# A change to a kernel

A Trainium2 kernel in raw Bass. Each change is traced through the code before it is run; then its result is given, and at the end why.

## The inputs

From the reference program:

~~~python
D_MODEL = 1024
BATCH = 1
SEQ = 1024
DEPTH = 1
DEC_BATCH = 8
DEC_SEQ = 8
PAST_LEN = 1024
PAGE_SIZE = 128
MIX_WIDTH = D_MODEL
LRU_WIDTH = MIX_WIDTH // 2
LRU_BLOCKS = 8
LRU_BLOCK = LRU_WIDTH // LRU_BLOCKS
CONV_WIDTH = 4
LRU_C = 8.0
ATTN_HEADS = 8
HEAD_DIM = (MIX_WIDTH - LRU_WIDTH) // ATTN_HEADS
KV_HEADS = 2
GROUP = ATTN_HEADS // KV_HEADS
WINDOW = 128
ROPE_THETA = 10000.0
N_MEM = 256
X_HEADS = 4
X_HEAD_DIM = D_MODEL // X_HEADS
D_FF = 2816
EPS = 1e-6
Q_WIDTH = ATTN_HEADS * HEAD_DIM
KV_WIDTH = KV_HEADS * HEAD_DIM
IN_COLS = 2 * LRU_WIDTH + Q_WIDTH + 2 * KV_WIDTH
kernel_name = 'hymba_rglru_swa_macaron_memxattn_step'
~~~

The reference program's inputs, by name, type and shape:

~~~text
x_prompt: float32 [1, 1024, 1024]
x_sample: float32 [8, 8, 1024]
mem_prompt: float32 [1, 256, 1024]
cache_mem_k: float32 [1, 8, 256, 4, 256]
cache_mem_v: float32 [1, 8, 256, 4, 256]
cache_swa_k: float32 [1, 8, 128, 2, 64]
cache_swa_v: float32 [1, 8, 128, 2, 64]
state_conv: float32 [1, 8, 3, 512]
state_lru_h: float32 [1, 8, 512]
g_ffn1: float32 [1, 1024]
w1_gate: float32 [1, 1024, 2816]
w1_up: float32 [1, 1024, 2816]
w1_down: float32 [1, 2816, 1024]
g_mix: float32 [1, 1024]
w_in: float32 [1, 1024, 1792]
conv_w: float32 [1, 4, 512]
conv_b: float32 [1, 512]
w_a: float32 [1, 8, 64, 64]
b_a: float32 [1, 512]
w_i: float32 [1, 8, 64, 64]
b_i: float32 [1, 512]
lam: float32 [1, 512]
sink: float32 [1, 8]
g_lru_out: float32 [1, 512]
g_attn_out: float32 [1, 512]
w_out: float32 [1, 1024, 1024]
g_xattn: float32 [1, 1024]
g_mem: float32 [1, 1024]
w_cq: float32 [1, 1024, 1024]
w_ck: float32 [1, 1024, 1024]
w_cv: float32 [1, 1024, 1024]
w_co: float32 [1, 1024, 1024]
g_ffn2: float32 [1, 1024]
w2_gate: float32 [1, 1024, 2816]
w2_up: float32 [1, 1024, 2816]
w2_down: float32 [1, 2816, 1024]
g_final: float32 [1024]
~~~

## The kernel

This version passes the check below. Parts that the changes do not touch are left out, as marked.

~~~python
from contextlib import ExitStack
import numpy as np
import concourse.bass as bass
from concourse import mybir
F32 = mybir.dt.float32
F32R = mybir.dt.float32r
ALU = mybir.AluOpType
ACT = mybir.ActivationFunctionType
AX_X = mybir.AxisListType.X
P = 128
D = 1024
KT = D // P
SEQ = 1024
NS, LS = 8, 8
TS = NS * LS
T = TS + SEQ
# ... lines 17 to 19 left out
LRU = 512
LT = LRU // P
HD = 64
NH = 8
WIN = 128
NB = SEQ // WIN
KVH = 2
GRP = NH // KVH
NM = 256
XH = 4
XD = D // XH
EPS = 1e-6
IN_T = (2 * LRU + NH * HD + 2 * KVH * HD) // P
NEG = -1.0e30
CH = [(0, 364), (364, 362), (726, 362)]
NC = len(CH)
HALVES = [(0, T // 2), (T // 2, T // 2)]
M_U, M_G, M_Q, M_K, M_V = 0, 4, 8, 12, 13
DOWN_BANKS = (6, 7, 0, 3, 1, 4, 2, 5)
# ... lines 39 to 45 stand in the diff
NCST = _n
SM_CP, SM_CS, SM_HP, SM_HS = 0, LT * 3, LT * 3 + LT * NS * 3, LT * 3 + LT * NS * 3 + LT
NSM = SM_HS + LT * NS
PAIR_IN, PAIR_KV, PAIR_OUT, PAIR_CQ, PAIR_CO, PAIRS = 0, 7, 15, 19, 23, 27
GROUPS = [(PAIR_IN, PAIR_KV, 0, NC), (PAIR_KV, PAIR_OUT, 7 * NC, 0), (PAIR_OUT, PAIRS, 7 * NC, NC)]
NORMS = ("ffn1", "mix", "lru", "mem", "attn", "xattn", "ffn2", "final")
_SQUARES = {"lru": 2 * LT, "mem": 1, "attn": 2 * LT}
SQ0 = {k: sum(_SQUARES.get(j, 2 * KT) for j in NORMS[:n]) for n, k in enumerate(NORMS)}
SUM0 = {k: sum(1 if j == "mem" else NC for j in NORMS[:n]) for n, k in enumerate(NORMS)}
SPLIT0 = {k: n * NC * KT for n, k in enumerate(("ffn1", "mix", "cat", "xattn", "co", "ffn2"))}
def groups_before(pair):
    return max(base + (min(pair, b) - a) * each for a, b, base, each in GROUPS if pair > a) if pair else 0
class Steps:
    def __init__(self, eng, sem, base=0):
        self.eng, self.sem, self.base, self.n = eng, sem, base, 0
    def mark(self, ins):
        self.n += 1
        ins.then_inc(self.sem, 1)
        return self.base + self.n
    def done(self, ins):
        self.eng.wait_ge(self.sem, self.mark(ins))
def build(nc, t_in, t_out):
    ctx = ExitStack()
    with ctx:
        def sem(name):
            return ctx.enter_context(nc.semaphore(name))
        START = 16512
        LIMIT = 229344
        def at(name, shape, off, dt=F32):
            size = 4 * int(np.prod(shape[1:]))
            assert off % 32 == 0 and off + size <= LIMIT, (name, off, size)
            return nc.alloc_sbuf_tensor_at(name, shape, dt, offset=off)
        ROW = 4 * T
# ... lines 79 to 83 left out
        P0 = C0 + 928 + 512 + 576
# ... lines 85 to 87 left out
        rstd = at("rstd", [P, T], RS0)
# ... lines 89 to 95 left out
        ones = at("ones", [P, P], C0 + 928)
        small = at("small", [P, NSM], C0 + 1440)
        ACC0 = P0 + 68608
        lrup = at("lrup", [P, 8, LT], ACC0 + 2 * ROW)
        acc = at("acc", [P, T], ACC0)
        sq = at("sq", [P, T], ACC0 + ROW)
# ... lines 102 to 111 left out
        mix = at("mix", [P, IN_T, T], P0)
        t_conv = at("t_conv", [P, T], P0 + IN_T * ROW)
        t_a = at("t_a", [P, T], P0 + (IN_T + 1) * ROW)
        t_b = at("t_b", [P, T], P0 + (IN_T + 2) * ROW)
        bd = at("bd", [P, LT, 2, P], P0 + M_V * ROW)
# ... lines 117 to 122 stand in the diff
            cur[0] += -(-4 * int(np.prod(shape[1:])) // 32) * 32
            assert cur[0] <= RS0, name
# ... lines 125 to 127 left out
        masks = here("masks", [P, 2, 2 * WIN])
        ident = here("ident", [P, P])
        rotm = here("rotm", [P, P])
        s_m = [here(f"s_m{s}", [P, NH, 2 * WIN]) for s in range(2)]
# ... lines 132 to 141 left out
        SA0 = P0 + IN_T * ROW
        kc_T = at("kc_T", [P, NS, WIN], SA0)
        v_c = at("v_c", [P, NS, KVH * HD], SA0 + 4096)
        qs_r = at("qs_r", [P, NS, GRP, LS], SA0 + 8192)
        ks_r = at("ks_r", [P, TS], SA0 + 9216)
        mask_s = at("mask_s", [P, WIN + LS], SA0 + 9472)
        SM0 = A0 + 2 * ROW + 2048 + 1024
# ... lines 149 to 155 stand in the diff
        xq_b = here("xq_b", [P, KT, P])
        xs_m = [here(f"xs_m{s}", [P, XH, NM]) for s in range(2)]
# ... lines 158 to 167 left out
        ps = ctx.enter_context(nc.psum_tensor("ps", [P, 8, 512], F32))
        def c_(name, j=0, n=1):
            o, w = COLS[name]
            return cst[:, o + j:o + j + n]
# ... lines 172 to 175 left out
        x_in = [sem(f"x_in{c}") for c in range(NC)]
# ... lines 177 to 181 left out
        sq_done, sq_used = sem("sq_done"), sem("sq_used")
        ssq_mm, ssq_ev = sem("ssq_mm"), sem("ssq_ev")
        rms_done, rstd_done = sem("rms_done"), sem("rstd_done")
# ... lines 185 to 188 left out
        ffn = {"ffn1": ffn_sems("ffn1"), "ffn2": ffn_sems("ffn2")}
        w_in = [sem(f"w_in{s}") for s in range(2)]
        w_split = [sem(f"w_split{s}") for s in range(2)]
        w_mm = [sem(f"w_mm{s}") for s in range(2)]
        w_pool = sem("w_pool")
        STAGES = ("in", "out", "cq", "co")
        g_ev = {k: sem(f"{k}_ev") for k in STAGES}
# ... lines 196 to 198 left out
        lru_sp = sem("lru_sp")
        lru_mm = sem("lru_mm")
        lru_ev = sem("lru_ev")
        lru_r = sem("lru_r")
        lru_th = sem("lru_th")
        lru_a = sem("lru_a")
# ... lines 205 to 211 stand in the diff
        sc_mm, sc_taken, nmax_done, exp_done, p_done = (
            sem("sc_mm"), sem("sc_taken"), sem("nmax_done"), sem("exp_done"), sem("p_done"))
        pt_mm, pt_ev = sem("pt_mm"), sem("pt_ev")
        vt_mm, vt_ev = sem("vt_mm"), sem("vt_ev")
        pv_mm, o_ev = sem("pv_mm"), sem("o_ev")
        kv_ev = sem("kv_ev")
        rot_ev, v_st, mem_mm = sem("rot_ev"), sem("v_st"), sem("mem_mm")
        swa_own = sem("swa_own")
        mem_in = sem("mem_in")
        kvc_in = sem("kvc_in")
        s_rot_mm, s_rope, s_sc_mm, s_nmax, s_exp, s_p = (
            sem("s_rot_mm"), sem("s_rope"), sem("s_sc_mm"), sem("s_nmax"), sem("s_exp"), sem("s_p"))
        s_pt_mm, s_pt_ev, s_pv_mm, s_o_ev = sem("s_pt_mm"), sem("s_pt_ev"), sem("s_pv_mm"), sem("s_o_ev")
# ... lines 225 to 237 left out
        def _(sp):
# ... lines 239 to 258 left out
            def load_pairs(a, b):
                with sp.Fori(a, b) as p:
                    for s in range(2):
                        sp.wait_ge(w_split[s], p)
                        sp.dma_start(w_raw[s][:, :, :], pair_src(s, p)).then_inc(w_in[s], 16)
# ... lines 264 to 272 stand in the diff
            sp.wait_ge(f["dn_split"], FI)
# ... lines 274 to 287 stand in the diff
            load_pairs(PAIR_KV + 1, PAIR_CO)
            sp.wait_ge(w_mm[1], groups_before(PAIR_CO))
            sp.dma_start(x_id[:, :], t_in["ident"]).then_inc(x_tab, 16)
            def load_keys(b, s):
                sp.dma_start(ck_T[s][:, :, :], t_in["ck"][b, :, :, :]).then_inc(ck_in[s], 16)
# ... lines 293 to 312 left out
        def _(pool):
# ... lines 314 to 320 left out
                steps = Steps(pool, f["pool_own"], t * 3)
# ... lines 322 to 353 left out
            def split_pairs(first, last, pair0, base):
                with pool.Fori(first, last) as p:
                    for s in range(2):
# ... lines 357 to 362 stand in the diff
            with pool.Fori(1, NB // 2) as i:
                for s in range(2):
                    pool.wait_ge(mem_mm, i * 4)
# ... lines 366 to 380 left out
        def _(pe):
# ... lines 382 to 389 left out
            def product(out, wh, wl, c, feed):
                o, n = CH[c]
                for k in range(KT):
                    if feed:
                        pe.wait_ge(act_lo_done, SPLIT0[feed] + c * KT + k + 1)
# ... lines 395 to 413 stand in the diff
            def down(f, j, t_before, by_chunk=False):
                pe.wait_ge(f["dn_split"], j + 1)
# ... lines 416 to 427 left out
            def ffn_layer(f, key, before, by_chunk=False):
                def after_gu(t):
                    def taken(c):
                        pe.wait_ge(f["gate_ev"], t * NC + c + 1)
                        pe.wait_ge(f["up_ev"], t * NC + c + 1)
                    return taken
                def after_down(j):
                    def taken(c):
                        at_ = max(DOWN_BANKS.index(c), DOWN_BANKS.index(3 + c))
                        pe.wait_ge(f["dn_ev"], j * (NC * KT) + (NC * KT - 8) + at_ + 1 + 8)
                    return taken
                before()
                gu(f, 0, 0, feed=key, norm=key)
                gu(f, 1, 1, taken=after_gu(0))
                with pe.Fori(1, FI) as i:
                    gu(f, i * 2, 0, taken=after_gu(i * 2 - 1))
                    down(f, i - 1, i * 2)
                    gu(f, i * 2 + 1, 1, taken=after_down(i - 1))
                down(f, FI - 1, FT - 1, by_chunk)
# ... lines 447 to 462 left out
            def lru_gates(ct):
# ... lines 464 to 467 left out
                for j in range(2 * NC):
                    n_ = ct * 2 * NC + j
                    o, n = CH[j % NC]
                    if n_ >= 2:
                        pe.wait_ge(lru_ev, n_ - 1)
                    pe.matmul(ps[:, 6 + n_ % 2, 0:n], bd[:, ct, j // NC, :], mix[:, M_U + ct, o:o + n],
                              start=True, stop=True).then_inc(lru_mm, 1)
            plain("in", PAIR_IN, 4, "mix", norm="mix")
            for m in range(8, IN_T):
# ... lines 477 to 486 stand in the diff
            def blk(b):
                return bass.ds(b * WIN + TS, WIN)
# ... lines 489 to 542 left out
            def block_step(b, s, more=True, rot=True):
# ... lines 544 to 551 left out
                if rot:
                    pe.wait_ge(rot_ev, b + 3)
# ... lines 554 to 564 stand in the diff
            pe.wait_ge(rot_ev, 2)
            turn_v(0)
            pe.wait_ge(memn_lo_done, 1)
            with pe.Fori(0, NB // 2 - 1) as i:
# ... lines 569 to 600 stand in the diff
                    r = slice(kv * HD, kv * HD + HD)
                    out = ps[r, 6, b * 32:(b + 1) * 32]
# ... lines 603 to 675 left out
        def _(act):
# ... lines 677 to 679 left out
            def square(key, m, src, ready):
                ready(m)
                for h, (o, n) in enumerate(HALVES):
# ... lines 683 to 692 stand in the diff
                        ready(c)
                    for k in range(KT):
                        act.activation(act_hi[:, k, o:o + n], src(k)[:, o:o + n], ACT.Copy,
                                       scale=c_(gain, k) if gain else 1.0).then_inc(act_hi_done, 1)
            def ffn_tile(f, t, s, down_done):
# ... lines 698 to 700 left out
                if down_done is not None:
                    act.wait_ge(f["dn_mm"], down_done)
# ... lines 703 to 711 stand in the diff
            def x_tile(k):
                return x[:, k, :]
# ... lines 714 to 723 stand in the diff
            rms("mix")
            for ct in range(LT):
                act.wait_ge(conv_done, ct + 1)
                act.activation(mix[:, M_U + ct, :], t_conv[:, :], ACT.Copy).then_inc(conv_back, 1)
            act.wait_ge(g_ev["in"], 6 + 8 * NC)
            act.activation(mix[:, M_G:M_G + LT, :], mix[:, M_G:M_G + LT, :], ACT.Gelu_apprx_tanh)\
               .then_inc(gate_gelu, 1)
            for ct in range(LT):
# ... lines 732 to 740 left out
                act.wait_ge(lru_ev, ct * 2 * NC + NC)
                act.activation(t_conv[:, :], t_a[:, :], ACT.Tanh, scale=lrup[:, 6, ct:ct + 1]).then_inc(lru_th, 1)
                act.activation(t_a[:, :], t_a[:, :], ACT.Exp, scale=lrup[:, 7, ct:ct + 1]).then_inc(lru_a, 1)
                act.wait_ge(lru_q, ct + 1)
                act.activation(t_conv[:, :], t_conv[:, :], ACT.Sqrt).then_inc(lru_s, 1)
# ... lines 746 to 756 stand in the diff
                for h in range(NH):
                    act.activation(s_m[s][:, h, :], s_m[s][:, h, :], ACT.Exp, bias=st8[:, 1, h:h + 1],
                                   scale=HD ** -0.5, accum_out=st8[:, 4, h:h + 1])
                act.activation(st8[:, 3, :], st8[:, 2, :], ACT.Exp).then_inc(exp_done, 1)
# ... lines 761 to 763 left out
            def block_step(b, s, more=True):
                for kv in range(KVH):
                    act.wait_ge(pt_mm, b * 2 + kv + 1)
                    act.activation(p_T[:, :, kv * GRP:(kv + 1) * GRP, :], ps[:, 4:6, :], ACT.Copy)\
                       .then_inc(pt_ev, 1)
                if more:
                    exps(b + 1, 1 - s)
                    take_v(b + 1, 1 - s)
# ... lines 772 to 774 left out
            with act.Fori(0, NB // 2 - 1) as i:
                block_step(i * 2, 0)
                block_step(i * 2 + 1, 1)
            block_step(NB - 2, 0)
            act.wait_ge(rope_done, NB)
# ... lines 780 to 788 stand in the diff
               .then_inc(stored, 16)
            act.dma_start(t_out["v_sample"][0:WIN - LS, :, :], v_c[LS:WIN, :, :]).then_inc(stored, 16)
            act.wait_ge(s_pt_ev, 1)
            act.dma_start(t_out["v_sample"][WIN - LS:WIN, :, :], vs_n[:, :, :]).then_inc(stored, 16)
# ... lines 793 to 798 left out
            act.activation(pcs_T[:, :, :], ps[:, 2, :], ACT.Copy).then_inc(s_pt_ev, 1)
            act.activation(pns_T[:, :, :], ps[0:LS, 3, :], ACT.Copy).then_inc(s_pt_ev, 1)
            def cat_tile(k):
                return mix[:, M_U + k, :] if k < LT else mix[:, M_Q + k - LT, :]
            act.wait_ge(s_o_ev, 1)
# ... lines 804 to 811 stand in the diff
                def ready(m):
                    act.wait_ge(g_ev[stage], m * NC + (6 + NC))
# ... lines 814 to 874 left out
        def _(dve):
            own = Steps(dve, dve_own)
            def take_out(out, src):
                return dve.tensor_scalar(out, src, 1.0, None, ALU.mult)
            def add_square(key, m):
                for h, (o, n) in enumerate(HALVES):
                    dve.wait_ge(sq_done, m * 2 + (SQ0[key] + h + 1))
                    if isinstance(m, int) and m == 0:
                        dve.tensor_copy(acc[:, o:o + n], sq[:, o:o + n]).then_inc(sq_used, 1)
                    else:
# ... lines 885 to 898 stand in the diff
                        then(c)
            def lo_parts(key, src, gain=None, chunks=range(NC)):
                for c in chunks:
                    o, n = CH[c]
                    for k in range(KT):
                        dve.wait_ge(act_hi_done, SPLIT0[key] + c * KT + k + 1)
                        hi = act_hi[:, k, o:o + n].bitcast(F32)
                        if gain:
                            ins = dve.scalar_tensor_tensor(out=act_lo[:, k, o:o + n], in0=src(k)[:, o:o + n],
                                                           scalar=c_(gain, k), in1=hi, op0=ALU.mult,
                                                           op1=ALU.subtract)
                        else:
                            ins = dve.tensor_tensor(act_lo[:, k, o:o + n], src(k)[:, o:o + n], hi, ALU.subtract)
                        ins.then_inc(act_lo_done, 1)
# ... lines 913 to 938 left out
            def ffn_take(f, j, m, c, n_):
                o, n = CH[c]
# ... lines 941 to 952 stand in the diff
                    for n_ in range(NC * KT):
                        ffn_take(f, i - 1, n_ // NC, n_ % NC, n_)
                    ffn_lo(f, i * 2, 0)
                    ffn_hidden(f, i * 2 + 1)
                    ffn_lo(f, i * 2 + 1, 1)
                dve.wait_ge(f["dn_ev"], (FI - 1) * NC * KT + 8)
            def x_tile(k):
                return x[:, k, :]
            def scaled_take(stage, s, p, dst):
                for c, (o, n) in enumerate(CH):
                    dve.wait_ge(w_mm[s], slot_groups(stage, p, c))
                    dve.tensor_tensor(dst[:, o:o + n], ps[:, 3 * s + c, 0:n], rstd[:, o:o + n], ALU.mult)\
                       .then_inc(g_ev[stage], 1)
# ... lines 966 to 968 left out
            dve.memset(ones[:, :], 1.0).then_inc(ones_set, 1)
            dve.wait_ge(cst_in, 16)
# ... lines 971 to 995 stand in the diff
                dve.wait_ge(ffn["ffn1"]["dn_ev"], (FI - 1) * NC * KT + 8 + (c + 1) * KT)
                if c == NC - 1:
                    dve.sem_inc(g_ev["in"], 6)
                lo_parts("mix", x_tile, "g_mix", [c])
# ... lines 1000 to 1020 left out
                own.done(dve.tensor_scalar(t_conv[:, :], u, c_("conv_w", 3 * LT + ct), c_("conv_b", ct), ALU.mult,
                                           ALU.add))
# ... lines 1023 to 1042 left out
            def lru_scan(ct):
# ... lines 1044 to 1055 left out
                dve.tensor_tensor(u, u, g, ALU.mult).then_inc(lru_y, 1)
            for ct in range(LT):
                lru_gated(ct)
# ... lines 1059 to 1083 stand in the diff
            dve.memset(k_r[1][:, :], 0.0)
            own.done(dve.memset(v_n[1][:, :], 0.0))
            own.done(dve.tensor_scalar(st8[:, 7, :], c_("sink", 0, NH), HD ** 0.5, None, ALU.mult))
            dve.sem_inc(sc_taken, 1)
            dve.sem_inc(o_ev, 1)
# ... lines 1089 to 1092 left out
            def over(ap, n, w):
                return ap.unsqueeze(1).to_broadcast([P, n, w])
            def rope_read(b):
                sin = rope_sin[:, blk(b)]
                dve.wait_ge(rot_mm, b + 1)
                dve.tensor_tensor(rot_q[:, :, :], ps[:, 6, :].rearrange("p (g w) -> p g w", g=GRP),
                                  over(sin, GRP, WIN), ALU.mult)
                dve.tensor_tensor(rot_k[:, :], ps[:, 7, 0:WIN], sin, ALU.mult).then_inc(rot_ev, 1)
            def rope(b, s, steps):
                cos = rope_cos[:, blk(b)]
                dve.tensor_tensor(q_r[:, :, :], mix[:, M_Q:M_Q + GRP, blk(b)], over(cos, GRP, WIN), ALU.mult)
                steps.done(dve.tensor_tensor(k_r[s][:, :], mix[:, M_K, blk(b)], cos, ALU.mult))
                dve.wait_ge(rot_ev, b + 1)
                dve.tensor_tensor(q_r[:, :, :], q_r[:, :, :], rot_q[:, :, :], ALU.add)
                dve.tensor_tensor(k_r[s][:, :], k_r[s][:, :], rot_k[:, :], ALU.add).then_inc(rope_done, 1)
            def add_mask(b, s, mask):
                dve.wait_ge(sc_mm, b + 1)
                dve.tensor_tensor(s_m[s][:, :, :], ps[:, 0:4, :].rearrange("p a (h w) -> p (a h) w", w=2 * WIN),
                                  over(mask, NH, 2 * WIN), ALU.add).then_inc(sc_taken, 1)
            def maxima(b, s, steps):
                dve.wait_ge(sc_taken, b + 2)
                steps.done(dve.tensor_reduce(st8[:, 0, :], s_m[s][:, :, :], AX_X, ALU.max))
                steps.done(dve.tensor_tensor(st8[:, 0, :], st8[:, 0, :], st8[:, 7, :], ALU.max))
                steps.done(dve.tensor_scalar(st8[:, 1, :], st8[:, 0, :], -(HD ** -0.5), None, ALU.mult))
                dve.tensor_tensor(st8[:, 2, :], st8[:, 1, :], c_("sink", 0, NH), ALU.add).then_inc(nmax_done, 1)
            def probabilities(b, s, steps):
                dve.wait_ge(exp_done, b + 1)
                steps.done(dve.tensor_tensor(st8[:, 5, :], st8[:, 3, :], st8[:, 4, :], ALU.add))
                steps.done(dve.reciprocal(st8[:, 6, :], st8[:, 5, :]))
                dve.tensor_tensor(s_m[s][:, :, :], s_m[s][:, :, :],
                                  st8[:, 6, :].unsqueeze(2).to_broadcast([P, NH, 2 * WIN]), ALU.mult)\
                   .then_inc(p_done, 1)
            def stage_v(b):
                if not (isinstance(b, int) and b == 0):
# ... lines 1127 to 1157 stand in the diff
            stage_v(0)
            dve.wait_ge(swa_tab, 16)
# ... lines 1160 to 1163 left out
            probabilities(0, 0, first)
            with dve.Fori(0, NB // 2 - 1) as i:
# ... lines 1166 to 1172 stand in the diff
            dve.tensor_tensor(rot_q[:, :, 0:TS], ps[:, 6, 0:256].rearrange("p (g w) -> p g w", g=GRP),
                              over(sin, GRP, TS), ALU.mult)
            dve.tensor_tensor(rot_k[:, 0:TS], ps[:, 6, 256:256 + TS], sin, ALU.mult)
            dve.tensor_tensor(q_r[:, :, 0:TS], mix[:, M_Q:M_Q + GRP, 0:TS], over(cos, GRP, TS), ALU.mult)
            own.done(dve.tensor_tensor(ks_r[:, :], mix[:, M_K, 0:TS], cos, ALU.mult))
            dve.tensor_tensor(qs_r[:, :, :, :].rearrange("p b g t -> p g b t"),
# ... lines 1179 to 1209 stand in the diff
                    for c, (o, n) in enumerate(CH):
                        dve.wait_ge(w_mm[s], slot_groups(stage, p, c))
                        dve.tensor_tensor(to[:, o:o + n], ps[:, 3 * s + c, 0:n], to[:, o:o + n], ALU.add)\
                           .then_inc(g_ev[stage], 1)
# ... lines 1214 to 1249 left out
            X_STEPS = 4
# ... lines 1251 to 1304 left out
    rot = np.zeros((P, P), np.float32)
# ... lines 1306 to 1313 left out
    masks = np.stack([start, band], axis=1)
    tok, key = (np.arange(P) % LS)[:, None], np.arange(WIN + LS)[None, :]
    mask_s = np.where((key > tok) & (key <= tok + WIN), 0.0, NEG).astype(np.float32)
    return {"cos": np.cos(ang).astype(np.float32), "sin": np.sin(ang).astype(np.float32), "rotm": rot,
            "ident": np.eye(P, dtype=np.float32), "masks": np.ascontiguousarray(masks), "mask_s": mask_s}
def kernel(**inputs):
# ... lines 1320 to 1322 left out
    def per_tile(v):
        return v.reshape(-1, P).T
# ... lines 1325 to 1328 left out
    perm = np.concatenate([np.arange(h * HD, (h + 1) * HD) for h in heads])
# ... lines 1330 to 1348 left out
        bd[r, g // 2, 0, r] = a["w_a"][0, g]
        bd[r, g // 2, 1, r] = a["w_i"][0, g]
# ... lines 1351 to 1359 stand in the diff
        "sink_s": sink_s,
        "h0": a["state_lru_h"][0].T.reshape(LT, P, NS).transpose(1, 0, 2).reshape(P, LT * NS),
# ... lines 1362 to 1377 left out
    t_in = {k: nc.dram_tensor(f"in_{k}", v.shape, F32, kind="ExternalInput").ap() for k, v in host.items()}
# ... lines 1379 to 1398 left out
~~~

## The check

Each version is built for the chip and then run in the instruction-level simulator with its race detector on. The run must end, and the outputs must be finite and agree with the reference within bounds. A version can fail by a data race, a semaphore race, a deadlock, NaN or inf, wrong values, a read of memory that it has not written, or a refusal by the build. The simulator fills memory that was never written with NaN and refuses most reads of bytes that still belong to an earlier tile.

## Change 1, to the kernel above

~~~diff
--- before.py
+++ after.py
@@ -39,7 +39,7 @@
 COLS = {}
 _n = 0
 for _name, _w in [("g_ffn1", KT), ("g_mix", KT), ("g_xattn", KT), ("g_ffn2", KT), ("g_mem", KT), ("g_final", KT),
-                  ("g_lru_out", LT), ("g_attn_out", LT), ("conv_w", 4 * LT), ("conv_b", LT), ("b_a", LT),
+                  ("g_cat", KT), ("conv_w", 4 * LT), ("conv_b", LT), ("b_a", LT),
                   ("b_i", LT), ("lam", LT), ("sink", NH), ("sink_s", 4), ("h0", LT * NS), ("hist", LT * NS * 3)]:
     COLS[_name] = (_n, _w)
     _n += _w
@@ -117,6 +117,8 @@
         mem_kT = at("mem_kT", [P, KT, NM], P0 + M_G * ROW)
         mem_v = at("mem_v", [P, 2, D], P0 + M_G * ROW + 8192)
         mem_raw = at("mem_raw", [P, KT, NM], P0 + M_G * ROW + 8192)
+        lru_rstd = at("lru_rstd", [P, T], P0 + (IN_T + 2) * ROW)
+        mem_sq = at("mem_sq", [P, KT, NM], P0 + IN_T * ROW)
         cur = [A0]
         def here(name, shape, dt=F32):
             tns = at(name, shape, cur[0], dt)
@@ -149,7 +151,7 @@
         ss_m = at("ss_m", [P, 4, WIN + LS], SM0)
         pcs_T = at("pcs_T", [P, 4, P], SM0 + 2208)
         pns_T = at("pns_T", [LS, 4, P], SM0 + 2208 + 2048)
-        vs_n = at("vs_n", [LS, NS, KVH * HD], SM0 + 8192)
+        vs_n = at("vs_n", [LS, NS, KVH * HD], ACC0)
         xq = at("xq", [P, KT, T], P0 + 33792)
         cur[0] = A0
         x_id = here("x_id", [P, P])
@@ -205,7 +207,7 @@
         lru_q = sem("lru_q")
         lru_s = sem("lru_s")
         lru_y = sem("lru_y")
-        lru_normed = sem("lru_normed")
+        lru_normed, mem_normed, attn_normed = sem("lru_normed"), sem("mem_normed"), sem("attn_normed")
         swa_tab = sem("swa_tab")
         rope_tab = sem("rope_tab")
         rot_mm, rope_done = sem("rot_mm"), sem("rope_done")
@@ -264,9 +266,9 @@
             f = ffn["ffn1"]
             sp.dma_start(cst[:, :], t_in["cst"]).then_inc(cst_in, 16)
             for c, (o, n) in enumerate(CH):
-                sp.dma_start(x[:, :, o:o + n], t_in["x"][:, :, o:o + n]).then_inc(x_in[c], 16)
                 if c == 0:
                     load_gu(f, t_in["w_ffn1"], 0, first=True)
+                sp.dma_start(x[:, :, o:o + n], t_in["x"][:, :, o:o + n]).then_inc(x_in[c], 16)
             load_ffn(f, t_in["w_ffn1"])
             sp.wait_ge(f["gu_split"], FT)
             sp.dma_start(w_raw[0][:, :, :], pair_src(0, 0)).then_inc(w_in[0], 16)
@@ -274,14 +276,15 @@
             sp.dma_start(w_raw[1][:, :, :], pair_src(1, 0)).then_inc(w_in[1], 16)
             sp.wait_ge(g_ev["in"], 6 + 3)
             sp.dma_start(bd[:, :, :, :], t_in["bd"]).then_inc(bd_in, 16)
-            load_pairs(1, PAIR_KV + 1)
+            load_pairs(1, PAIR_KV)
+            sp.wait_ge(lru_y, LT)
+            sp.dma_start(mem_raw[:, :, :], t_in["mem"]).then_inc(mem_in, 16)
+            load_pairs(PAIR_KV, PAIR_KV + 1)
             sp.wait_ge(w_mm[1], groups_before(PAIR_KV))
             for dst, src in ((rotm, "rotm"), (rope_cos, "cos"), (rope_sin, "sin"), (ident, "ident")):
                 sp.dma_start(dst[:, :], t_in[src]).then_inc(rope_tab, 16)
             sp.dma_start(masks[:, :, :], t_in["masks"]).then_inc(swa_tab, 16)
-            sp.wait_ge(lru_y, LT)
-            sp.dma_start(mem_raw[:, :, :], t_in["mem"]).then_inc(mem_in, 16)
-            sp.wait_ge(ssq_mm, SUM0["mem"] + 1)
+            sp.wait_ge(lru_normed, LT)
             sp.dma_start(kc_T[:, :, :], t_in["kc"]).then_inc(kvc_in, 16)
             sp.dma_start(v_c[:, :, :], t_in["vc"]).then_inc(kvc_in, 16)
             sp.dma_start(mask_s[:, :], t_in["mask_s"]).then_inc(kvc_in, 16)
@@ -357,6 +360,10 @@
                         pool.wait_ge(w_mm[s], p * NC + (base - pair0 * NC))
                         split_plain(s, p)
             split_pairs(1, PAIR_KV + 1, PAIR_IN, 0)
+            pool.wait_ge(rstd_done, SUM0["lru"] + NC)
+            for ct in range(LT):
+                pool.tensor_tensor(mix[:, M_U + ct, :], mix[:, M_U + ct, :], lru_rstd[:, :], ALU.mult)\
+                    .then_inc(lru_normed, 1)
             for s in range(2):
                 pool.wait_ge(mem_mm, 1 + s)
                 split_plain(s, PAIR_KV + 1)
@@ -395,19 +402,24 @@
                     ins = three(out, [(wh[:, k, :], wl[:, k, :], act_hi[:, k, o:o + n], act_lo[:, k, o:o + n])],
                                 k == 0, k == KT - 1)
                 return ins
-            def sum_squares(key, chunks, adds):
+            def sum_squares(key, chunks, adds, src=acc):
                 pe.wait_ge(sq_used, SQ0[key] + adds)
                 for c, (o, n) in enumerate(chunks):
                     if c >= 2:
                         pe.wait_ge(ssq_ev, SUM0[key] + c - 1)
-                    pe.matmul(ps[:, 6 + c % 2, 0:n], ones[:, :], acc[:, o:o + n], start=True, stop=True)\
+                    pe.matmul(ps[:, 6 + c % 2, 0:n], ones[:, :], src[:, o:o + n], start=True, stop=True)\
                       .then_inc(ssq_mm, 1)
             def gu(f, t, s, feed=None, taken=None, norm=None):
-                pe.wait_ge(f["gu_split"], t + 1)
+                if feed:
+                    pe.wait_ge(f["pool_own"], 2)
+                else:
+                    pe.wait_ge(f["gu_split"], t + 1)
                 for c, (o, n) in enumerate(CH):
                     if taken:
                         taken(c)
                     product(ps[:, c, 0:n], w_hi[s], w_lo[s], c, feed).then_inc(f["gate_mm"], 1)
+                    if feed and c == 0:
+                        pe.wait_ge(f["gu_split"], t + 1)
                     product(ps[:, 3 + c, 0:n], up_hi[s], up_lo[s], c, None).then_inc(f["up_mm"], 1)
                     if norm and c == 0:
                         sum_squares(norm, CH, 2 * KT)
@@ -477,10 +489,10 @@
                 if m < 8 + LT:
                     lru_gates(m - 8)
                 tile("in", m // 2, m % 2, m * NC)
-            pe.wait_ge(lru_ev, LT * 2 * NC)
-            sum_squares("lru", CH, 2 * LT)
-            pe.wait_ge(ssq_ev, SUM0["lru"] + NC)
-            sum_squares("mem", [(0, NM)], 1)
+                if m == IN_T - 2:
+                    sum_squares("lru", CH, 2 * LT)
+                    pe.wait_ge(ssq_ev, SUM0["lru"] + NC)
+            sum_squares("mem", [(0, NM)], 1, sq)
             pe.wait_ge(ssq_ev, SUM0["mem"] + 1)
             pe.wait_ge(g_ev["in"], 6 + 3 * IN_T)
             pe.wait_ge(rope_tab, 64)
@@ -554,11 +566,35 @@
                 else:
                     pe.wait_ge(o_ev, b + 1)
                 memory_tile(b, s, 0)
+                if not more:
+                    sample_scores()
                 weigh(b, s, 0)
                 memory_tile(b, s, 1)
                 weigh(b, s, 1).then_inc(pv_mm, 1)
                 if more:
                     turn_v(b + 1)
+            def sample_rotate():
+                pe.wait_ge(o_ev, NB)
+                pe.matmul(ps[:, 6, 0:GRP * TS], rotm[:, :], mix[:, M_Q:M_Q + GRP, 0:TS], start=True, stop=True)
+                pe.matmul(ps[:, 6, 256:256 + TS], rotm[:, :], mix[:, M_K, 0:TS], start=True, stop=True)\
+                  .then_inc(s_rot_mm, 1)
+                pe.wait_ge(pt_ev, NB * 2 - 1)
+                for b in range(NS):
+                    pe.transpose(ps[0:LS, 4 + b // 4, (b % 4) * P:(b % 4 + 1) * P],
+                                 mix[:, M_V, b * LS:(b + 1) * LS], ident[:, :]).then_inc(s_rot_mm, 1)
+                pe.wait_ge(s_pt_ev, 1)
+            def sample_scores():
+                pe.wait_ge(kvc_in, 48)
+                pe.wait_ge(s_rope, 1)
+                pe.wait_ge(sc_taken, NB + 1)
+                for b in range(NS):
+                    for kv in range(KVH):
+                        r = slice(kv * HD, kv * HD + HD)
+                        q = qs_r[r, b, :, :]
+                        out = ps[32 * (b % 4):32 * (b % 4) + 32, (b // 4) * 2 + kv, 0:WIN + LS]
+                        pe.matmul(out[:, 0:WIN], q, kc_T[r, b, :], start=True, stop=True)
+                        ins = pe.matmul(out[:, WIN:WIN + LS], q, ks_r[r, b * LS:(b + 1) * LS], start=True, stop=True)
+                ins.then_inc(s_sc_mm, 1)
             rotate(0)
             scores(0, 0)
             rotate(1)
@@ -569,32 +605,15 @@
                 block_step(i * 2, 0)
                 block_step(i * 2 + 1, 1)
             block_step(NB - 2, 0, rot=False)
+            sample_rotate()
             block_step(NB - 1, 1, more=False, rot=False)
-            pe.wait_ge(kvc_in, 48)
-            pe.wait_ge(o_ev, NB + 1)
-            pe.matmul(ps[:, 6, 0:GRP * TS], rotm[:, :], mix[:, M_Q:M_Q + GRP, 0:TS], start=True, stop=True)
-            pe.matmul(ps[:, 6, 256:256 + TS], rotm[:, :], mix[:, M_K, 0:TS], start=True, stop=True)\
-              .then_inc(s_rot_mm, 1)
-            pe.wait_ge(pt_ev, NB * 2 + 1)
-            for b in range(NS):
-                pe.transpose(ps[0:LS, 4 + b // 4, (b % 4) * P:(b % 4 + 1) * P], mix[:, M_V, b * LS:(b + 1) * LS],
-                             ident[:, :]).then_inc(s_rot_mm, 1)
-            pe.wait_ge(s_rope, 1)
-            pe.wait_ge(sc_taken, NB + 1)
-            for b in range(NS):
-                for kv in range(KVH):
-                    r = slice(kv * HD, kv * HD + HD)
-                    q = qs_r[r, b, :, :]
-                    out = ps[32 * (b % 4):32 * (b % 4) + 32, (b // 4) * 2 + kv, 0:WIN + LS]
-                    pe.matmul(out[:, 0:WIN], q, kc_T[r, b, :], start=True, stop=True)
-                    ins = pe.matmul(out[:, WIN:WIN + LS], q, ks_r[r, b * LS:(b + 1) * LS], start=True, stop=True)
-            ins.then_inc(s_sc_mm, 1)
             pe.wait_ge(s_p, 1)
             for t in range(4):
                 pe.transpose(ps[:, 2, t * P:(t + 1) * P], ss_m[:, t, 0:WIN], ident[:, :])
                 ins = pe.transpose(ps[0:LS, 3, t * P:(t + 1) * P], ss_m[:, t, WIN:WIN + LS], ident[:, :])
             ins.then_inc(s_pt_mm, 1)
             pe.wait_ge(s_pt_ev, 3)
+            pe.wait_ge(o_ev, NB + 1)
             for b in range(NS):
                 for kv in range(KVH):
                     t, j = (b // 4) * 2 + kv, b % 4
@@ -683,10 +702,10 @@
                     if not (isinstance(m, int) and m == 0):
                         act.wait_ge(sq_used, m * 2 + (SQ0[key] + h - 1))
                     act.activation(sq[:, o:o + n], src[:, o:o + n], ACT.Square).then_inc(sq_done, 1)
-            def rms(key, chunks=CH):
+            def rms(key, chunks=CH, of=rstd):
                 for c, (o, n) in enumerate(chunks):
                     act.wait_ge(ssq_ev, SUM0[key] + c + 1)
-                    act.activation(rstd[:, o:o + n], rstd[:, o:o + n], ACT.Sqrt).then_inc(rms_done, 1)
+                    act.activation(of[:, o:o + n], of[:, o:o + n], ACT.Sqrt).then_inc(rms_done, 1)
             def hi_parts(key, src, gain=None, ready=None):
                 for c, (o, n) in enumerate(CH):
                     if ready:
@@ -703,9 +722,13 @@
                 for c, (o, n) in enumerate(CH):
                     act.wait_ge(f["hid_f"], t * NC + c + 1)
                     act.activation(hid_hi[s][:, o:o + n], hid_t[:, o:o + n], ACT.Copy).then_inc(f["hid_hi"], 1)
-            def ffn_layer(f):
+            def lru_parameters():
+                act.wait_ge(lru_sp, 1)
+                act.activation(lrup[:, 2, :], lrup[:, 2, :], ACT.Exp, scale=-1.0).then_inc(lru_sp, 1)
+            def ffn_layer(f, between=lambda: None):
                 ffn_tile(f, 0, 0, None)
                 ffn_tile(f, 1, 1, None)
+                between()
                 with act.Fori(1, FI) as i:
                     ffn_tile(f, i * 2, 0, i * (NC * KT))
                     ffn_tile(f, i * 2 + 1, 1, i * (NC * KT))
@@ -714,10 +737,8 @@
             act.wait_ge(cst_in, 16)
             hi_parts("ffn1", x_tile, "g_ffn1", ready=lambda c: act.wait_ge(x_in[c], 16))
             squares("ffn1", KT, x_tile, lambda m: None)
-            act.wait_ge(lru_sp, 1)
-            act.activation(lrup[:, 2, :], lrup[:, 2, :], ACT.Exp, scale=-1.0).then_inc(lru_sp, 1)
             rms("ffn1")
-            ffn_layer(ffn["ffn1"])
+            ffn_layer(ffn["ffn1"], lru_parameters)
             hi_parts("mix", x_tile, "g_mix",
                      ready=lambda c: act.wait_ge(ffn["ffn1"]["dn_ev"], 8 + (FI - 1) * NC * KT + KT * (c + 1)))
             squares("mix", KT, x_tile, lambda m: None)
@@ -746,11 +767,12 @@
             act.wait_ge(lru_y, LT)
             act.dma_start(t_out["small"], small[:, :]).then_inc(stored, 16)
             squares("lru", LT, lambda m: mix[:, M_U + m, :], lambda m: None)
-            rms("lru")
             act.wait_ge(mem_in, 16)
-            act.activation(s_m[0][:, :, :], mem_raw[:, :, :], ACT.Square).then_inc(sq_done, 1)
-            rms("mem", [(0, NM)])
-            act.wait_ge(lru_normed, LT + KT)
+            act.activation(mem_sq[:, :, :], mem_raw[:, :, :], ACT.Square).then_inc(sq_done, 1)
+            rms("lru", of=lru_rstd)
+            rms("mem", [(0, NM)], of=acc)
+            act.wait_ge(mem_normed, 1)
+            act.wait_ge(w_mm[1], groups_before(PAIR_KV))
             act.activation(memn_hi[:, :, :], mem_raw[:, :, :], ACT.Copy).then_inc(memn_hi_done, 1)
             def exps(b, s):
                 act.wait_ge(nmax_done, b + 1)
@@ -780,9 +802,9 @@
             act.wait_ge(vt_ev, NB)
             act.dma_start(t_out["k_prompt"], k_r[1][:, :]).then_inc(stored, 16)
             act.dma_start(t_out["v_prompt"], v_n[1][:, :]).then_inc(stored, 16)
-            block_step(NB - 1, 1, more=False)
             act.wait_ge(s_rot_mm, 1 + NS)
             act.activation(vs_n[:, :, :], ps[0:LS, 4:6, :], ACT.Copy).then_inc(s_pt_ev, 1)
+            block_step(NB - 1, 1, more=False)
             act.wait_ge(s_rope, 1)
             act.dma_start(t_out["k_sample"][:, :, 0:WIN - LS], kc_T[:, :, LS:WIN]).then_inc(stored, 16)
             act.dma_start(t_out["k_sample"][:, :, WIN - LS:WIN], ks_r[:, :].rearrange("p (b t) -> p b t", b=NS))\
@@ -804,8 +826,8 @@
             act.wait_ge(stored, 16 * 7)
             squares("attn", LT, lambda m: mix[:, M_Q + m, :], lambda m: None)
             rms("attn")
-            act.wait_ge(lru_normed, 2 * LT + KT)
-            hi_parts("cat", cat_tile)
+            act.wait_ge(lru_normed, LT)
+            hi_parts("cat", cat_tile, "g_cat", ready=lambda c: act.wait_ge(attn_normed, c + 1))
             act.dma_start(t_out["mem_k"], mem_kT[:, :, :]).then_inc(stored, 16)
             act.dma_start(t_out["mem_v"], mem_v[:, :, :]).then_inc(stored, 16)
             def plain_squares(stage, key):
@@ -885,14 +907,14 @@
                         dve.wait_ge(sq_used, m * 2 + (SQ0[key] + h - 1))
                         dve.tensor_tensor(acc[:, o:o + n], acc[:, o:o + n], sq[:, o:o + n], ALU.add)\
                            .then_inc(sq_used, 1)
-            def inverse_rms(key, width, chunks=CH, then=None):
+            def inverse_rms(key, width, chunks=CH, then=None, to=rstd):
                 for c, (o, n) in enumerate(chunks):
                     dve.wait_ge(ssq_mm, SUM0[key] + c + 1)
-                    dve.tensor_scalar(rstd[:, o:o + n], ps[:, 6 + c % 2, 0:n], 1.0 / width, EPS, ALU.mult, ALU.add)\
+                    dve.tensor_scalar(to[:, o:o + n], ps[:, 6 + c % 2, 0:n], 1.0 / width, EPS, ALU.mult, ALU.add)\
                        .then_inc(ssq_ev, 1)
                 for c, (o, n) in enumerate(chunks):
                     dve.wait_ge(rms_done, SUM0[key] + c + 1)
-                    dve.reciprocal(rstd[:, o:o + n], rstd[:, o:o + n]).then_inc(rstd_done, 1)
+                    dve.reciprocal(to[:, o:o + n], to[:, o:o + n]).then_inc(rstd_done, 1)
                     if then or c == len(chunks) - 1:
                         dve.wait_ge(rstd_done, SUM0[key] + c + 1)
                     if then:
@@ -941,12 +963,13 @@
                 dve.wait_ge(f["dn_mm"], j * (NC * KT) + (n_ + 1))
                 dve.scalar_tensor_tensor(out=x[:, m, o:o + n], in0=ps[:, DOWN_BANKS[n_ % 8], 0:n], scalar=0.5,
                                          in1=x[:, m, o:o + n], op0=ALU.mult, op1=ALU.add).then_inc(f["dn_ev"], 1)
-            def ffn_layer(f, key):
+            def ffn_layer(f, key, between=lambda: None):
                 inverse_rms(key, D)
                 dve.sem_inc(f["dn_ev"], 8)
                 for t in range(2):
                     ffn_hidden(f, t)
                     ffn_lo(f, t, t)
+                between()
                 with dve.Fori(1, FI) as i:
                     ffn_hidden(f, i * 2)
                     dve.wait_ge(f["dn_ev"], i * (NC * KT) + (8 - NC * KT))
@@ -971,25 +994,26 @@
             lo_parts("ffn1", x_tile, "g_ffn1")
             for m in range(KT):
                 add_square("ffn1", m)
-            lam, neg, e, den, z, z2, ser = (c_("lam", 0, LT), lrup[:, 1, :], lrup[:, 2, :], lrup[:, 3, :],
-                                            lrup[:, 0, :], lrup[:, 4, :], lrup[:, 5, :])
-            own.done(dve.tensor_scalar(neg, lam, -1.0, None, ALU.mult))
-            dve.tensor_tensor(e, lam, neg, ALU.max).then_inc(lru_sp, 1)
-            dve.wait_ge(lru_sp, 2)
-            own.done(dve.tensor_scalar(den, e, 2.0, None, ALU.add))
-            own.done(dve.reciprocal(den, den))
-            own.done(dve.tensor_tensor(z, e, den, ALU.mult))
-            own.done(dve.tensor_tensor(z2, z, z, ALU.mult))
-            own.done(dve.tensor_scalar(ser, z2, 1.0 / 17, 1.0 / 15, ALU.mult, ALU.add))
-            for k in (13, 11, 9, 7, 5, 3, 1):
-                own.done(dve.tensor_tensor(ser, ser, z2, ALU.mult))
-                own.done(dve.tensor_scalar(ser, ser, 1.0 / k, None, ALU.add))
-            own.done(dve.tensor_tensor(ser, ser, z, ALU.mult))
-            own.done(dve.tensor_scalar(ser, ser, 16.0, None, ALU.mult))
-            own.done(dve.tensor_scalar(neg, neg, 0.0, 8.0, ALU.max, ALU.mult))
-            own.done(dve.tensor_tensor(lrup[:, 6, :], ser, neg, ALU.add))
-            own.done(dve.tensor_scalar(lrup[:, 7, :], lrup[:, 6, :], -1.0, None, ALU.mult))
-            ffn_layer(ffn["ffn1"], "ffn1")
+            def lru_parameters():
+                lam, neg, e, den, z, z2, ser = (c_("lam", 0, LT), lrup[:, 1, :], lrup[:, 2, :], lrup[:, 3, :],
+                                                lrup[:, 0, :], lrup[:, 4, :], lrup[:, 5, :])
+                own.done(dve.tensor_scalar(neg, lam, -1.0, None, ALU.mult))
+                dve.tensor_tensor(e, lam, neg, ALU.max).then_inc(lru_sp, 1)
+                dve.wait_ge(lru_sp, 2)
+                own.done(dve.tensor_scalar(den, e, 2.0, None, ALU.add))
+                own.done(dve.reciprocal(den, den))
+                own.done(dve.tensor_tensor(z, e, den, ALU.mult))
+                own.done(dve.tensor_tensor(z2, z, z, ALU.mult))
+                own.done(dve.tensor_scalar(ser, z2, 1.0 / 17, 1.0 / 15, ALU.mult, ALU.add))
+                for k in (13, 11, 9, 7, 5, 3, 1):
+                    own.done(dve.tensor_tensor(ser, ser, z2, ALU.mult))
+                    own.done(dve.tensor_scalar(ser, ser, 1.0 / k, None, ALU.add))
+                own.done(dve.tensor_tensor(ser, ser, z, ALU.mult))
+                own.done(dve.tensor_scalar(ser, ser, 16.0, None, ALU.mult))
+                own.done(dve.tensor_scalar(neg, neg, 0.0, 8.0, ALU.max, ALU.mult))
+                own.done(dve.tensor_tensor(lrup[:, 6, :], ser, neg, ALU.add))
+                own.done(dve.tensor_scalar(lrup[:, 7, :], lrup[:, 6, :], -1.0, None, ALU.mult))
+            ffn_layer(ffn["ffn1"], "ffn1", lru_parameters)
             for c in range(NC):
                 for m in range(KT):
                     ffn_take(ffn["ffn1"], FI - 1, m, c, c * KT + m)
@@ -1059,25 +1083,20 @@
                 if ct:
                     scaled_take("in", (ct - 1) % 2, (7 + ct) // 2, mix[:, 7 + ct, :])
                 lru_scan(ct)
-            for m in range(7 + LT, IN_T):
-                scaled_take("in", m % 2, m // 2, mix[:, m, :])
-            def norm_tiles(first, gain, before):
-                for ct in range(LT):
-                    tile_ = mix[:, first + ct, :]
-                    dve.scalar_tensor_tensor(out=tile_, in0=tile_, scalar=c_(gain, ct), in1=rstd[:, :], op0=ALU.mult,
-                                             op1=ALU.mult).then_inc(lru_normed, 1)
-                dve.wait_ge(lru_normed, before + LT)
+            scaled_take("in", 1, 5, mix[:, 11, :])
             for ct in range(LT):
                 add_square("lru", ct)
-            inverse_rms("lru", LRU)
-            norm_tiles(M_U, "g_lru_out", 0)
+            scaled_take("in", 0, 6, mix[:, 12, :])
+            inverse_rms("lru", LRU, to=lru_rstd)
             dve.wait_ge(sq_done, SQ0["mem"] + 1)
-            dve.tensor_reduce(acc[:, 0:NM], s_m[0][:, :, :].rearrange("p k t -> p t k"), AX_X, ALU.add)\
+            dve.tensor_reduce(sq[:, 0:NM], mem_sq[:, :, :].rearrange("p k t -> p t k"), AX_X, ALU.add)\
                .then_inc(sq_used, 1)
-            inverse_rms("mem", D, [(0, NM)])
+            inverse_rms("mem", D, [(0, NM)], to=acc)
             for k in range(KT):
-                dve.scalar_tensor_tensor(out=mem_raw[:, k, :], in0=mem_raw[:, k, :], scalar=c_("g_mem", k),
-                                         in1=rstd[:, 0:NM], op0=ALU.mult, op1=ALU.mult).then_inc(lru_normed, 1)
+                ins = dve.scalar_tensor_tensor(out=mem_raw[:, k, :], in0=mem_raw[:, k, :], scalar=c_("g_mem", k),
+                                               in1=acc[:, 0:NM], op0=ALU.mult, op1=ALU.mult)
+            ins.then_inc(mem_normed, 1)
+            scaled_take("in", 1, 6, mix[:, 13, :])
             dve.wait_ge(memn_hi_done, 1)
             dve.tensor_tensor(memn_lo[:, :, :], mem_raw[:, :, :], memn_hi[:, :, :].bitcast(F32), ALU.subtract)\
                .then_inc(memn_lo_done, 1)
@@ -1127,31 +1146,31 @@
                     dve.wait_ge(vt_mm, b)
                 take_out(v_b[:, :], mix[:, M_V, blk(b)]).then_inc(v_st, 1)
             ROPE_STEPS, SWA_STEPS = 1, 5
-            def block_step(b, s, more=True, rot=True):
-                steps = Steps(dve, swa_own, b * (ROPE_STEPS + SWA_STEPS) + (2 * ROPE_STEPS + SWA_STEPS))
-                if more:
-                    add_mask(b + 1, 1 - s, masks[:, 1, :])
-                if rot:
-                    rope_read(b + 2)
-                if more:
-                    maxima(b + 1, 1 - s, steps)
-                if rot:
-                    rope(b + 2, s, steps)
-                if more:
-                    stage_v(b + 1)
-                for j in range(2):
-                    dve.wait_ge(mem_mm, b * 2 + j + 1)
-                    if s == 0:
-                        to, src = mem_kT[:, bass.ds(b + j, 1), :].squeeze(1), ps[:, 7, 256:512]
-                    else:
-                        to, src = mem_v[:, j, bass.ds(b * P - P, 2 * P)], ps[:, 7, 256:512]
-                    take_out(to, src).then_inc(kv_ev, 1)
-                if more:
-                    probabilities(b + 1, 1 - s, steps)
-                    assert steps.n == SWA_STEPS + (ROPE_STEPS if rot else 0)
+            def take_memory(b, s, j):
+                dve.wait_ge(mem_mm, b * 2 + j + 1)
+                if s == 0:
+                    to = mem_kT[:, bass.ds(b + j, 1), :].squeeze(1)
+                else:
+                    to = mem_v[:, j, bass.ds(b * P - P, 2 * P)]
+                take_out(to, ps[:, 7, 256:512]).then_inc(kv_ev, 1)
+            def take_result(b):
                 dve.wait_ge(pv_mm, b + 1)
                 take_out(mix[:, M_Q:M_Q + GRP, blk(b)], ps[:, 6, :].rearrange("p (g w) -> p g w", g=GRP))\
                     .then_inc(o_ev, 1)
+            def block_step(b, s, rot=True):
+                steps = Steps(dve, swa_own, b * (ROPE_STEPS + SWA_STEPS) + (2 * ROPE_STEPS + SWA_STEPS))
+                add_mask(b + 1, 1 - s, masks[:, 1, :])
+                if rot:
+                    rope_read(b + 2)
+                maxima(b + 1, 1 - s, steps)
+                if rot:
+                    rope(b + 2, s, steps)
+                stage_v(b + 1)
+                for j in range(2):
+                    take_memory(b, s, j)
+                probabilities(b + 1, 1 - s, steps)
+                assert steps.n == SWA_STEPS + (ROPE_STEPS if rot else 0)
+                take_result(b)
             first = Steps(dve, swa_own, 0)
             rope_read(0)
             rope(0, 0, first)
@@ -1166,7 +1185,6 @@
                 block_step(i * 2, 0)
                 block_step(i * 2 + 1, 1)
             block_step(NB - 2, 0, rot=False)
-            block_step(NB - 1, 1, more=False, rot=False)
             own.base, own.n = own.base + own.n, 0
             dve.wait_ge(s_rot_mm, 1)
             cos, sin = rope_cos[:, 0:TS], rope_sin[:, 0:TS]
@@ -1179,31 +1197,43 @@
                               q_r[:, :, 0:TS].rearrange("p g (b t) -> p g b t", b=NS),
                               rot_q[:, :, 0:TS].rearrange("p g (b t) -> p g b t", b=NS), ALU.add)
             dve.tensor_tensor(ks_r[:, :], ks_r[:, :], rot_k[:, 0:TS], ALU.add).then_inc(s_rope, 1)
+            take_memory(NB - 1, 1, 0)
             own.done(dve.tensor_scalar(st8[:, 7, 0:4], c_("sink_s", 0, 4), HD ** 0.5, None, ALU.mult))
             dve.wait_ge(kvc_in, 48)
             dve.wait_ge(s_sc_mm, 1)
-            own.done(dve.tensor_tensor(ss_m[:, :, :], ps[:, 0:4, 0:WIN + LS], over(mask_s[:, :], 4, WIN + LS), ALU.add))
+            own.done(dve.tensor_tensor(ss_m[:, :, :], ps[:, 0:4, 0:WIN + LS], over(mask_s[:, :], 4, WIN + LS),
+                                       ALU.add))
             own.done(dve.tensor_reduce(st8[:, 0, 0:4], ss_m[:, :, :], AX_X, ALU.max))
             own.done(dve.tensor_tensor(st8[:, 0, 0:4], st8[:, 0, 0:4], st8[:, 7, 0:4], ALU.max))
             own.done(dve.tensor_scalar(st8[:, 1, 0:4], st8[:, 0, 0:4], -(HD ** -0.5), None, ALU.mult))
             dve.tensor_tensor(st8[:, 2, 0:4], st8[:, 1, 0:4], c_("sink_s", 0, 4), ALU.add).then_inc(s_nmax, 1)
+            take_memory(NB - 1, 1, 1)
             dve.wait_ge(s_exp, 1)
             own.done(dve.tensor_tensor(st8[:, 5, 0:4], st8[:, 3, 0:4], st8[:, 4, 0:4], ALU.add))
             own.done(dve.reciprocal(st8[:, 6, 0:4], st8[:, 5, 0:4]))
             dve.tensor_tensor(ss_m[:, :, :], ss_m[:, :, :],
                               st8[:, 6, 0:4].unsqueeze(2).to_broadcast([P, 4, WIN + LS]), ALU.mult).then_inc(s_p, 1)
+            take_result(NB - 1)
             dve.wait_ge(s_pv_mm, 1)
             dve.tensor_copy(mix[:, M_Q:M_Q + GRP, 0:TS].rearrange("p g (b t) -> p g b t", b=NS),
                             ps[:, 6, 0:256].rearrange("p (b g t) -> p g b t", b=NS, g=GRP)).then_inc(s_o_ev, 1)
             dve.wait_ge(stored, 16 * 7)
             for ct in range(LT):
                 add_square("attn", ct)
-            inverse_rms("attn", LRU)
-            norm_tiles(M_Q, "g_attn_out", LT + KT)
+            dve.sem_inc(g_ev["out"], 6)
             def cat_tile(k):
                 return mix[:, M_U + k, :] if k < LT else mix[:, M_Q + k - LT, :]
-            dve.sem_inc(g_ev["out"], 6)
-            lo_parts("cat", cat_tile)
+            def attn_norm(c):
+                o, n = CH[c]
+                for ct in range(LT):
+                    ins = dve.tensor_tensor(mix[:, M_Q + ct, o:o + n], mix[:, M_Q + ct, o:o + n], rstd[:, o:o + n],
+                                            ALU.mult)
+                ins.then_inc(attn_normed, 1)
+                if c:
+                    lo_parts("cat", cat_tile, "g_cat", [c - 1])
+            inverse_rms("attn", LRU, then=attn_norm)
+            dve.wait_ge(attn_normed, NC)
+            lo_parts("cat", cat_tile, "g_cat", [NC - 1])
             def plain_residual(stage, pair0, key):
                 def take(m, p, s):
                     to = x[:, m, :] if isinstance(m, int) else x[:, bass.ds(m, 1), :].squeeze(1)
@@ -1351,9 +1381,9 @@
     sink = a["sink"][0]
     sink_s = np.tile(np.repeat(sink.reshape(KVH, GRP).T, LS, axis=0), (4, 2))
     parts = {
-        **{g: per_tile(a[g][0]) for g in ("g_ffn1", "g_mix", "g_xattn", "g_ffn2", "g_mem", "g_lru_out", "conv_b",
+        **{g: per_tile(a[g][0]) for g in ("g_ffn1", "g_mix", "g_xattn", "g_ffn2", "g_mem", "conv_b",
                                           "b_a", "b_i", "lam")},
-        "g_attn_out": per_tile(a["g_attn_out"][0][perm]),
+        "g_cat": per_tile(np.concatenate([a["g_lru_out"][0], a["g_attn_out"][0][perm]])),
         "g_final": per_tile(a["g_final"]),
         "conv_w": np.concatenate([per_tile(a["conv_w"][0, j]) for j in range(4)], axis=1),
         "sink": np.tile(sink, (P, 1)),
~~~

### Trace

1. Hunks in order.
- COLS: `g_cat` (8 columns) replaces `g_lru_out` and `g_attn_out` (4+4).
- New buffers: `lru_rstd` at P0+(IN_T+2)*ROW, `mem_sq` at P0+IN_T*ROW. `vs_n` moves to ACC0.
- New semaphores `mem_normed`, `attn_normed`.
- SP: the first weights load before x. The `mem` load moves earlier, and the kc/vc loads wait on `lru_normed` instead of `ssq_mm`.
- Pool: multiplies the four M_U tiles by `lru_rstd`.
- PE: `sum_squares` gets `src`, and the first gate waits on `pool_own`. The lru sum follows tile 12. Sample rotation and scores move into the last blocks.
- ACT: `rms(of=)`, a later `lru_parameters`, `mem_sq` squares, an earlier `vs_n` copy, and gain in `hi_parts("cat")`.
- DVE: `inverse_rms(to=)`, a later `lru_parameters`, reduce into `sq`, mem norm from `acc`, reordered takes, split last block, `attn_norm` by chunk.
- Host: `g_cat` is concatenated.

2. COLS. The widths sum to 48+8+16+4+4+4+4+8+4+32+96 = 228 columns, 912 bytes. `ones` starts at C0+928, so the table fits. The host concatenates 512+512 gains, which `per_tile` turns into 8 columns, in the order of `cat_tile`.

3. Address map, relative to P0. T = 64+1024 = 1088, so ROW = 4352. IN_T = (1024+512+256)/128 = 14.
- `mix`: 0..60928.
- `t_conv`: 60928..65280. `t_a`: 65280..69632. `t_b`: 69632..73984.
- `acc` at ACC0 = 68608: 68608..72960.
- `sq`: 72960..77312.
- `lrup`: from 77312.
- new `lru_rstd`: 16*4352 = 69632..73984.
- new `mem_sq`: 8*256*4 = 8192 bytes, 60928..69120.
- `kc_T`: 60928..65024. `v_c`: 65024..69120. `qs_r`: 69120..70144. `ks_r`: 70144..70400. `mask_s`: 70400..70944.

So `lru_rstd` shares bytes with `acc` from column 256 on, and with `sq` columns 0..255. `mem_sq` shares 512 bytes with `acc` columns 0..127.

4. FFN1 start. Does `pe.wait_ge(f["gu_split"], t + 1)` still precede the up product? Yes, after gate chunk 0. Gate chunk 0 rests on `pool_own` 2; the pool lines that raise it are left out, so that meaning stays open. The x load merely follows the first weights on SP.

5. `lru_parameters`. DVE raises `lru_sp` after its two first hidden tiles. ACT waits for it after its own two tiles, which those hidden tiles use. DVE then waits for 2, which ACT's Exp supplies. No cycle shows. `lrup` starts at 77312, clear of `sq`.

6. PE, lru sum. `pe.wait_ge(lru_ev, LT * 2 * NC)` is gone. DVE's `add_square("lru")` follows all four scans, and PE waits for `sq_used` at SQ0+8, so the gate reads of banks 6 and 7 are over by then. Tile 12 is issued before the sum and its DVE take comes after the add_squares, which matches, with no wait cycle.

7. Is `acc` still being read when `lru_rstd` is written? PE runs `src[:, o:o + n]` with src=acc: chunk 0 reads columns 0..363, chunk 1 reads 364..725, chunk 2 reads 726..1087. Only c = 2 waits, on `ssq_ev` SUM0+1. DVE waits `ssq_mm` SUM0+1, which is chunk 0 only, then writes `to[:, 0:364]` with to=lru_rstd. Those are bytes 69632..71088, or `acc` columns 256..619.

8. Chunk 1 reads columns 364..619 from the same bytes. PE's chunk 1 and DVE's first write both follow chunk 0, and no increment connects them. Worse, chunk 2 waits for that very DVE write. DVE's chunk 1 write covers `lru_rstd` 364..725, bytes 71088..72536, `acc` columns 620..981. It waits only for chunk 1's matmul, while chunk 2 reads 726..1087. Neither pair is ordered. In the old code the destination was `rstd`, in its own place at RS0.

9. Is the earlier ACT write into `mem_sq` ordered with `acc`? ACT issues the last lru square after `sq_used` SQ0+6, then waits only `mem_in` 16. SP issues that DMA after `lru_y` reaches LT and the pair loads, none of which depends on `acc`. ACT then writes `mem_sq`, whose k = 7 columns 128..255 are `acc` columns 0..127. DVE's last additions to `acc[:, 0:544]` (SQ0+7) and PE's chunk 0 read of `acc` have no edge to this write. `rms("lru")` with its `ssq_ev` wait stands after the square, so it gives no help. A second race, and one that can occur before step 8.

10. `sq[:, 0:NM]` reduction. It writes 72960..73984, which is `lru_rstd` columns 832..1087. Pool reads all of `lru_rstd` after `rstd_done`. DVE proceeds from the end of `inverse_rms` to `sq_done` SQ0["mem"]+1 and the reduce, with no wait on `lru_normed`. Pool's four multiplies and that write are unordered: a third race, with wrong scales possible in the tail columns.

11. `acc[:, 0:NM]` as the mem rstd is 68608..69632, clear of `lru_rstd`. It overlaps `mem_sq`, whose only reader is the earlier DVE reduce; PE's `ssq_mm` for mem depends on that reduce's `sq_used`, which closes this pair.

12. `vs_n` at 68608, [8, 8, 128], runs to 72704 on partitions 0..7. It covers `v_c` past 68608, `qs_r`, `ks_r` and `mask_s`. ACT writes it after `s_rot_mm` 1+NS, while the kc/vc loads, queries and keys may be live. These are further conflicts and would spoil the sample values.

13. `attn_norm`: each chunk waits for its `rstd_done`, and `lo_parts` lags one chunk behind. ACT waits for `attn_normed` c+1. M_U uses `lru_normed` LT on ACT. DVE reads through `act_hi_done`, which follows it. Closed.

14. Could the overlaps be unreal? Lines 102 to 111 are left out, but `acc`, `sq`, `mix`, `t_b` and ACC0 are all printed. The existing `dve.wait_ge(stored, 16 * 7)` before the attn squares fits `acc` lying over the sample buffers. The allocator takes explicit offsets, and the passing code already overlaps `t_b` with `acc`, so no build refusal is expected.

15. Weighing. No fault appears in FFN1 from the printed lines. The first conflicts come at the lru norm: `mem_sq` against `acc`, then `lru_rstd` against PE's reads of `acc`. The second is present on every schedule, since no edge exists between the pair. Wrong values would follow, but the race detector should report first. The forecast is a data race in SBUF.

Verdict before the run: it fails with a data race (chance of passing: 4 in 100).

### Result

The version failed with a data race.

~~~text
RaceCondition: Single-core race (core 0)
READ(acc_61) without proper synchronization with prior op WRITE(mem_sq_88) which is Activation instruction #270, but this READ is only synchronized with Activation instructions through #268.
Prior Instruction I-6230 : ACT Activation wait:S[mem_in]>=16 out=[dt.float32@mem_sq_88_set:[[2048, 128], [1, 2048]]] in=[dt.float32@mem_raw_86_set:[[2048, 128], [1, 2048]], 0, 1, 0] func=ActivationFunctionType.Square  update:S[sq_done]++1
Current Instruction I-7746 : DVE TensorTensor wait:S[sq_used]>=37 out=[dt.float32@acc_61_set:[[1088, 128], [1, 544]]] in=[dt.float32@acc_61_set:[[1088, 128], [1, 544]], dt.float32@sq_62_set:[[1088, 128], [1, 544]]] op=AluOpType.add  update:S[sq_used]++1
~~~

## Trying a fix

Step 9 found this: `mem_sq` reaches into `acc`, and the square after `mem_in` 16 (Activation #270) is unordered with the addition at `sq_used` 37, synchronized only through #268. Steps 7, 8, 10 and 12 name the sibling overlaps; separate bytes cure them.

~~~diff
--- before.py
+++ after.py
@@ -118,6 +118,6 @@
         mem_v = at("mem_v", [P, 2, D], P0 + M_G * ROW + 8192)
         mem_raw = at("mem_raw", [P, KT, NM], P0 + M_G * ROW + 8192)
-        lru_rstd = at("lru_rstd", [P, T], P0 + (IN_T + 2) * ROW)
-        mem_sq = at("mem_sq", [P, KT, NM], P0 + IN_T * ROW)
+        lru_rstd = at("lru_rstd", [P, T], P0 + IN_T * ROW)
+        mem_sq = at("mem_sq", [P, KT, NM], P0 + M_G * ROW)
         cur = [A0]
         def here(name, shape, dt=F32):
@@ -152,5 +152,5 @@
         pcs_T = at("pcs_T", [P, 4, P], SM0 + 2208)
         pns_T = at("pns_T", [LS, 4, P], SM0 + 2208 + 2048)
-        vs_n = at("vs_n", [LS, NS, KVH * HD], ACC0)
+        vs_n = at("vs_n", [LS, NS, KVH * HD], ACC0 + ROW)
         xq = at("xq", [P, KT, T], P0 + 33792)
         cur[0] = A0
@@ -286,4 +286,5 @@
             sp.dma_start(masks[:, :, :], t_in["masks"]).then_inc(swa_tab, 16)
             sp.wait_ge(lru_normed, LT)
+            sp.wait_ge(mem_normed, 1)
             sp.dma_start(kc_T[:, :, :], t_in["kc"]).then_inc(kvc_in, 16)
             sp.dma_start(v_c[:, :, :], t_in["vc"]).then_inc(kvc_in, 16)
@@ -807,4 +808,5 @@
             block_step(NB - 1, 1, more=False)
             act.wait_ge(s_rope, 1)
+            act.wait_ge(kvc_in, 48)
             act.dma_start(t_out["k_sample"][:, :, 0:WIN - LS], kc_T[:, :, LS:WIN]).then_inc(stored, 16)
             act.dma_start(t_out["k_sample"][:, :, WIN - LS:WIN], ks_r[:, :].rearrange("p (b t) -> p b t", b=NS))\
~~~

`mem_sq` takes `mem_kT`'s 8192 bytes, free after `lru_y`; `lru_rstd` takes finished `t_conv`'s 4352; `vs_n` needs 4096 of `sq`'s 4352. `mem_normed` keeps the `v_c` load off the memory scale in `acc`, and `kvc_in` 48 restores the edge that `k_sample` lost when PE's wait moved. Neither wait closes a cycle in the printed lines. Left-out buffers and the reordered last block remain the risk; a pass is likely. Chance of passing: 80 in 100.

The patched version passed the check.

The run confirms the new addresses and both waits together, not each alone; the patched version was not run on a chip. The patch cures the fault. It gives up the overlap of the cache loads with the memory norm. The forecast's "restores the edge that `k_sample` lost" rests on left-out lines: a `pt_mm` wait may still follow PE's `kvc_in` wait, which would make the added ACT wait redundant.

## Why change 1 failed

Engines are ordered only through waits, so scratch on bytes that another engine last used needs one after that use, directly or through a chain of waits. The first kernel squared into `s_m[0]`, after `rms("lru")`, whose `ssq_ev` waits follow the additions to `acc`. A chip can be harmed: memory squares could replace partial sums. The Trainium skill's architecture overview calls unsynchronised access by independent engines to the same memory a real hazard.

The trace in hindsight. The forecast was right. Step 9 decided it: it names the very pair reported, with the right overlap.

Step 4 left the meaning of `pool_own` 2 open on left-out lines; the patched version keeps that wait.

The patched version has none of the overlaps that steps 7, 8, 10 and 12 name. For steps 7, 8 and 10, `lru_rstd` ends at P0+65280, below `acc` and `sq`. For step 12, `vs_n` is at P0+72960..77056, past `mask_s`, which ends at P0+70944.

The trace missed two conflicts, both with loads that wait for `lru_normed` but for nothing after the memory norm. `kc_T` and `v_c` (60928..69120) load over `mem_sq`, which DVE's reduce may still be reading; the move of `mem_sq` removes that overlap. `v_c` (65024..69120) also loads over `acc[:, 0:NM]`, which holds the memory rstd from 68608 to 69632; `sp.wait_ge(mem_normed, 1)` closes that one.

To carry over. When a change places new scratch at a fixed offset, or moves a load earlier, write out each buffer's start and end in bytes. For every overlap between engines or with a DMA, find the wait that puts the new use after the last read or write of the old contents, directly or through other waits, not one that merely stands nearby.
